# A change to a kernel

A Trainium2 kernel in Tile. Each change is traced through the code before it is run; then its result is given, and at the end why.

## The inputs

From the reference program:

~~~python
D_MODEL = 2048
BATCH = 1
SEQ = 256
DEPTH = 1
ATTN_HEADS = 8
ATTN_HEAD_DIM = 128
MOBA_BLOCK = 256
MOBA_TOPK = 3
MOBA_Q_CHUNK = 64
REL_BUCKETS = 32
REL_MAX_DIST = 128
RET_HEADS = 8
RET_KEY_DIM = 128
RET_VAL_DIM = 256
RET_CHUNK = 128
ROPE_BASE = 10000.0
FFN_DIM = 5632
CONV_WIDTH = 3
EPS = 1e-6
ATTN_WIDTH = ATTN_HEADS * ATTN_HEAD_DIM
RET_QK_WIDTH = RET_HEADS * RET_KEY_DIM
RET_V_WIDTH = RET_HEADS * RET_VAL_DIM
IN_SPLITS = (ATTN_WIDTH, ATTN_WIDTH, ATTN_WIDTH, RET_QK_WIDTH, RET_QK_WIDTH,
             RET_V_WIDTH, RET_V_WIDTH, D_MODEL, D_MODEL)
IN_WIDTH = sum(IN_SPLITS)
N_MOD = 6
kernel_name = "hybrid_moba_retention_block"
_drawn_inputs = setup_inputs
def setup_inputs(seed: int = 0) -> dict:
    key = jax.random.key(seed)
    ks = jax.random.split(key, 18)
    f32 = jnp.float32
    L = DEPTH
    def nrm(k, shape, scale):
        return jax.random.normal(k, shape, f32) * scale
    return {
        "x": nrm(ks[0], (BATCH, SEQ, D_MODEL), 1.0),
        "c": nrm(ks[1], (BATCH, D_MODEL), 1.0),
        "w_ada": nrm(ks[2], (L, D_MODEL, N_MOD * D_MODEL), D_MODEL ** -0.5),
        "b_ada": nrm(ks[3], (L, N_MOD * D_MODEL), 0.01),
        "norm1_g": 1.0 + nrm(ks[4], (L, D_MODEL), 0.02),
        "w_in": nrm(ks[5], (L, D_MODEL, IN_WIDTH), D_MODEL ** -0.5),
        "q_norm_g": 1.0 + nrm(ks[6], (L, ATTN_HEAD_DIM), 0.02),
        "k_norm_g": 1.0 + nrm(ks[7], (L, ATTN_HEAD_DIM), 0.02),
        "rel_bias": nrm(ks[8], (REL_BUCKETS, ATTN_HEADS), 0.3),
        "ret_norm_g": 1.0 + nrm(ks[9], (L, RET_V_WIDTH), 0.02),
        "w_attn_br": nrm(ks[10], (L, ATTN_WIDTH, D_MODEL), ATTN_WIDTH ** -0.5),
        "w_ret_br": nrm(ks[11], (L, RET_V_WIDTH, D_MODEL), RET_V_WIDTH ** -0.5),
        "w_o": nrm(ks[12], (L, D_MODEL, D_MODEL), D_MODEL ** -0.5),
        "norm2_g": 1.0 + nrm(ks[13], (L, D_MODEL), 0.02),
        "w_up": nrm(ks[14], (L, D_MODEL, 2 * FFN_DIM), D_MODEL ** -0.5),
        "conv_w": nrm(ks[15], (L, CONV_WIDTH, 2 * FFN_DIM), CONV_WIDTH ** -0.5),
        "conv_b": nrm(ks[16], (L, 2 * FFN_DIM), 0.01),
        "w_down": nrm(ks[17], (L, FFN_DIM, D_MODEL), FFN_DIM ** -0.5),
    }
def setup_inputs(seed=0):
    import zlib
    import numpy as np
    out = dict(_drawn_inputs(seed))
    spreads = {}
    factors = {'b_ada': 3.424,
     'norm1_g': 5.321,
     'q_norm_g': 8.0,
     'k_norm_g': 8.0,
     'rel_bias': 10.779,
     'ret_norm_g': 8.0,
     'norm2_g': 14.28,
     'conv_b': 33.289}
    for name, (base, spread) in spreads.items():
        noise = np.random.default_rng([zlib.crc32(name.encode()), seed]).standard_normal(out[name].shape)
        drawn = base * np.exp(spread * noise) if base else spread * noise
        out[name] = __import__('jax').numpy.asarray(drawn.astype(out[name].dtype))
    for name, factor in factors.items():
        out[name] = (out[name] * factor).astype(out[name].dtype)
    return out
~~~

## The kernel

This version passes the check below.

~~~python
import math
from contextlib import ExitStack
import numpy as np
import concourse.bass as bass
import concourse.tile as tile
from concourse import mybir
from concourse.masks import make_identity
from concourse._compat import with_exitstack
F32 = mybir.dt.float32
F32R = mybir.dt.float32r
AF = mybir.ActivationFunctionType
ALU = mybir.AluOpType
AX = mybir.AxisListType
P = 128
D = 2048
S = 256
KC = D // P
HEADS = 8
FFN = 5632
FT = FFN // P
NADA = 6 * D // P
EPS = 1e-6
NG = 6
NB = 512
STEPS = ((0, 3), (3, 6), (6, 11))
K2 = STEPS[-1][1]
ADA_FIRST = 0.75
ADA_RATE = 0.46
ADA_LAST = 0.38
SIDE_AHEAD = 150
FH = FT // 2
MASKED = -1e30
C_BADA = 0
C_G1 = C_BADA + NADA
C_G2 = C_G1 + KC
C_GR = C_G2 + KC
C_CW = C_GR + KC
C_CB = C_CW + 2 * FT * 3
C_GQ = C_CB + 2 * FT
C_GK = C_GQ + 1
N_SMALL = C_GK + 1
class Side:
    def __init__(self, tc, width):
        self.tc = tc
        self.width, self.active, self.queue = width, [], []
        self.paced, self.rate, self.due = None, 0.0, 0.0
    def add(self, gen):
        self.queue.append(gen)
    def pace(self, gen, rate):
        self.paced, self.rate, self.due = gen, rate, 0.0
    def until(self, done):
        while self.paced is not None and not done():
            if next(self.paced, self) is self:
                self.paced = None
    def pump(self, n=1.0):
        while len(self.active) < self.width and self.queue:
            self.active.append([self.queue.pop(0), 0])
        for e in list(self.active):
            e[1] -= n
            if e[1] <= 0:
                with self.tc.high_priority(offset=SIDE_AHEAD):
                    e[1] = next(e[0], None)
                if e[1] is None:
                    self.active.remove(e)
        self.due += self.rate * n
        while self.paced is not None and self.due >= 1:
            self.due -= 1
            next(self.paced, None)
    def drain(self):
        while self.active or self.queue:
            self.pump()
@with_exitstack
def block_kernel(ctx, tc, a, out):
    nc = tc.nc
    cpool = ctx.enter_context(tc.tile_pool(name="cpool", bufs=1))
    upool = ctx.enter_context(tc.tile_pool(name="upool", bufs=46))
    wpool = ctx.enter_context(tc.tile_pool(name="wpool", bufs=4))
    tpool = ctx.enter_context(tc.tile_pool(name="tpool", bufs=6))
    spool = ctx.enter_context(tc.tile_pool(name="spool", bufs=12))
    psum = ctx.enter_context(tc.tile_pool(name="psum", bufs=8, space=bass.MemoryType.PSUM))
    dpool = ctx.enter_context(tc.tile_pool(name="dpool", bufs=1, space=bass.MemoryType.DRAM))
    side = Side(tc, 2)
    def unit(name, dt=F32, shape=(P, 2, S)):
        return upool.tile(list(shape), dt, tag="u", name=name)
    def tmp(name, shape=(P, S), dt=F32):
        return tpool.tile(list(shape), dt, tag="t", name=name)
    def small(name, w):
        return spool.tile([P, w], F32, tag="s", name=name)
    def bank(name):
        return psum.tile([P, 512], F32, tag="ps", name=name)
    c4 = tmp("c4", (4, 512))
    nc.sync.dma_start(c4, a["c"].rearrange("o (p n) -> (o p) n", p=4))
    sm = cpool.tile([P, N_SMALL], F32, name="sm")
    nc.scalar.dma_start(sm[:, :C_CW], a["small"][:, :C_CW])
    xT = cpool.tile([P, KC, S], F32, tag="x", name="xT")
    for q in range(4):
        nc.sync.dma_start(xT[:, 4 * q:4 * q + 4, :], a["xT"][:, 4 * q:4 * q + 4, :])
    ones = cpool.tile([P, P], F32, name="ones")
    nc.vector.memset(ones, 1.0)
    ident = cpool.tile([P, P], F32, name="ident")
    make_identity(nc, ident)
    eps = cpool.tile([P, 1], F32, name="eps")
    nc.vector.memset(eps, EPS)
    parts = cpool.tile([P, NADA, 2], F32, name="parts")
    mod = cpool.tile([P, NADA], F32, name="mod")
    def split(hi, lo, src):
        nc.scalar.copy(hi, src)
        nc.vector.tensor_tensor(lo, src, hi.bitcast(F32), op=ALU.subtract)
    def row_selectors(name, rows, first, n):
        t = tmp(name, (rows, n, P), F32R)
        nc.scalar.copy(t, ident[:rows, first:first + n].unsqueeze(2).to_broadcast([rows, n, P]))
        return t
    warm = small("warm", 1)
    nc.scalar.activation(warm, eps, AF.Silu)
    crow = cpool.tile([P, D], F32, name="crow")
    sel4 = row_selectors("sel4", 4, 0, 4)
    c4h = tmp("c4h", (4, 512), F32R)
    c4l = tmp("c4l", (4, 512), F32R)
    split(c4h, c4l, c4)
    for q in range(4):
        ps = bank(f"c_{q}")
        nc.tensor.matmul(ps, sel4[:, q], c4h, start=True, stop=False)
        nc.tensor.matmul(ps, sel4[:, q], c4l, start=False, stop=True)
        nc.scalar.activation(crow[:, q * 512:(q + 1) * 512], ps, AF.Silu)
    def chunk(dram, c0, w):
        return dram[c0 * P:(c0 + w) * P].rearrange("(p c) -> p c", p=P)
    def load_split(src, w, name):
        raw = wpool.tile([P, 1024], F32, tag="raw", name=f"raw_{name}", bufs=9)
        nc.sync.dma_start(raw[:, :w], src)
        hi = wpool.tile([P, 1024], F32R, tag="hi", name=f"hi_{name}")
        lo = wpool.tile([P, 1024], F32R, tag="lo", name=f"lo_{name}")
        split(hi[:, :w], lo[:, :w], raw[:, :w])
        return hi, lo
    def ada(jt, pin=False):
        for h in range(2):
            t = wpool.tile([P, 1024], F32, tag="raw", name=f"ada_{jt}_{h}", bufs=9)
            nc.sync.dma_start(t, a["w_ada"][jt, h])
            ins = nc.vector.scalar_tensor_tensor(t, t, 1.0, crow[:, h * 1024:(h + 1) * 1024],
                                                 op0=ALU.mult, op1=ALU.mult, accum_out=parts[:, jt, h:h + 1])
            if pin:
                tc.keep_in_program_order(ins)
            yield
    def mods_of(eng, j0, n):
        m = mod[:, j0:j0 + n]
        eng.tensor_tensor(m, parts[:, j0:j0 + n, 0], parts[:, j0:j0 + n, 1], op=ALU.add)
        eng.tensor_tensor(m, m, sm[:, C_BADA + j0:C_BADA + j0 + n], op=ALU.add)
    def scales_of(eng, j0, n, g_col):
        m = mod[:, j0:j0 + n]
        eng.tensor_scalar_add(m, m, 1.0)
        eng.tensor_tensor(m, m, sm[:, g_col:g_col + n], op=ALU.mult)
    def tok(act, part, t):
        return act[part][:, t * P:(t + 1) * P]
    def row_chunk(ps, hi, lo, acts, k0, n, m):
        def one(t, k, part, w, first, last):
            nc.tensor.matmul(ps[t], tok(acts[k0 + k], part, t), w[:, k * NB:(k + 1) * NB], start=first, stop=last)
        order = []
        if k0 + m == n:
            for t in range(2):
                order += [(t, k, part, hi) for k in range(m) for part in range(2)] + [(t, k, 0, lo) for k in range(m)]
        else:
            order += [(t, k, part, hi) for k in range(m) for t in range(2) for part in range(2)]
            order += [(t, k, 0, lo) for k in range(m) for t in range(2)]
        for i, (t, k, part, w) in enumerate(order):
            left = [o for o in order[i + 1:] if o[0] == t]
            one(t, k, part, w, k0 + k == 0 and part == 0 and w is hi, k0 + m == n and not left)
    def row_block(dram, acts, name):
        ps = [bank(f"{name}_{t}") for t in range(2)]
        n = len(acts)
        for k0 in range(0, n, 2):
            m = min(2, n - k0)
            hi, lo = load_split(chunk(dram, k0 * NB, m * NB), m * NB, f"{name}_{k0}")
            row_chunk(ps, hi, lo, acts, k0, n, m)
            side.pump(m / 2)
        return ps
    def rstd_of(dst, src, scale):
        nc.scalar.activation(dst, src, AF.Sqrt, bias=eps[:dst.shape[0]], scale=scale)
        nc.vector.reciprocal(dst, dst)
    sums = []
    for q in range(8):
        sq = tmp(f"sq1_{q}", (P, 2, S))
        xq = xT[:, 2 * q:2 * q + 2, :]
        if q == 7:
            nc.vector.tensor_tensor(sq, xq, xq, op=ALU.mult)
        else:
            nc.scalar.activation(sq, xq, AF.Square)
        if q > 1:
            nc.vector.tensor_tensor(sq, sq, sums.pop(0), op=ALU.add)
        sums.append(sq)
    nc.vector.tensor_tensor(sums[1], sums[0], sums[1], op=ALU.add)
    nc.scalar.activation(warm, crow[:, D - 1:], AF.Sqrt, bias=eps, scale=0.0)
    stat = bank("stat1")
    for k in range(2):
        nc.tensor.matmul(stat[:, :S], ones, sums[1][:, k, :], start=(k == 0), stop=(k == 1))
    rstd = cpool.tile([P, S], F32, name="rstd")
    h1 = []
    def norm_tile(k):
        eng = nc.vector if k < 2 else nc.gpsimd
        mods_of(eng, KC + k, 1)
        mods_of(eng, k, 1)
        scales_of(eng, KC + k, 1, C_G1 + k)
        t = tmp(f"ht_{k}")
        eng.tensor_tensor(t, xT[:, k, :], rstd, op=ALU.mult)
        nc.scalar.activation(t, t, AF.Identity, bias=mod[:, k:k + 1], scale=mod[:, KC + k:KC + k + 1])
        h = unit(f"h1_{k}", F32R)
        split(h[:, 0], h[:, 1], t)
        return h[:, 0], h[:, 1]
    def modulated():
        for k in range(KC):
            yield from ada(KC + k, pin=(k == 0))
            yield from ada(k, pin=(k == 0))
            h1.append(norm_tile(k))
    side.pace(modulated(), ADA_FIRST)
    for _ in range(2):
        next(side.paced)
    rstd_of(rstd, stat[:, :S], 1.0 / D)
    acc = [[None, None] for _ in range(2 * NG)]
    for step, (ka, kb) in enumerate(STEPS):
        for g in range(NG):
            banks = [[bank(f"g{step}_{g}_{j}_{t}") for t in range(2)] for j in range(2)]
            for k in range(ka, kb):
                side.until(lambda: len(h1) > k)
                hi, lo = load_split(a["w_g"][k, g], 1024, f"g_{g}_{k}")
                for part, w in ((0, hi), (1, hi), (0, lo)):
                    for t in range(2):
                        for j in range(2):
                            nc.tensor.matmul(banks[j][t], tok(h1[k], part, t), w[:, j * NB:(j + 1) * NB],
                                             start=(k == ka and part == 0 and w is hi),
                                             stop=(k == kb - 1 and w is lo))
                side.pump()
            for j in range(2):
                for t in range(2):
                    n = 2 * g + j
                    if step == 0:
                        acc[n][t] = unit(f"acc_{n}_{t}", shape=(P, NB))
                        nc.scalar.copy(acc[n][t], banks[j][t])
                    elif j == 0:
                        e = tmp(f"ev{step}_{n}_{t}", (P, NB))
                        nc.scalar.copy(e, banks[j][t])
                        nc.gpsimd.tensor_tensor(acc[n][t], acc[n][t], e, op=ALU.add)
                    else:
                        nc.vector.tensor_tensor(acc[n][t], banks[j][t], acc[n][t], op=ALU.add)
    side.until(lambda: len(h1) == KC)
    mods = [2 * KC]
    def rest_of_mod():
        for jt in range(2 * KC, 6 * KC):
            yield from ada(jt, pin=True)
            if jt % KC == KC - 1:
                j0 = jt + 1 - KC
                mods_of(nc.gpsimd, j0, KC)
                if j0 == 4 * KC:
                    scales_of(nc.gpsimd, j0, KC, C_G2)
            mods[0] = jt + 1
    def finish_block(n):
        ps = row_block(a["w_pair"][n], h1[K2:], f"fp_{n}")
        for t in range(2):
            nc.vector.tensor_tensor(acc[n][t], ps[t], acc[n][t], op=ALU.add)
        return acc[n]
    x2 = cpool.tile([P, 2, D], F32, tag="x", name="x2")
    cosT = cpool.tile([P, 2, P // 2], F32, name="cosT")
    sinT = cpool.tile([P, 2, P], F32, name="sinT")
    for dst, src in ((sm[:, C_CW:], a["small"][:, C_CW:]), (cosT.rearrange("p t d -> p (t d)"), a["cos"]),
                     (sinT.rearrange("p t d -> p (t d)"), a["sin"]), (x2[:, 0], a["x"][0]), (x2[:, 1], a["x"][1])):
        nc.gpsimd.tensor_copy(dst[:, :1], acc[0][0][:, :1])
        nc.sync.dma_start(dst, src)
    def heads_of(n, name, scale=None):
        us = []
        for i in range(2):
            pt = bank(f"{name}_t{n}_{i}")
            for j in range(2):
                for t in range(2):
                    s = slice((2 * i + j) * P, (2 * i + j + 1) * P)
                    nc.tensor.transpose(pt[:, (2 * j + t) * P:(2 * j + t + 1) * P], acc[n][t][:, s], ident)
            u = unit(f"{name}_{n}_{i}", shape=(P, NB))
            if scale is None:
                nc.scalar.copy(u, pt)
            else:
                nc.scalar.activation(u, pt, AF.Copy, scale=scale)
            us.append(u)
        return us
    heads = 2 * HEADS
    ssq1 = cpool.tile([P, 2, heads], F32, name="ssq1")
    gg = cpool.tile([P, 1], F32, name="gg")
    qT, kT = [None] * 4, [None] * 4
    def query_heads(n):
        for t in range(2):
            sq = tmp(f"qksq_{n}_{t}", (P, NB))
            nc.scalar.activation(sq, acc[n][t], AF.Square)
            nc.vector.tensor_reduce(ssq1[:, t, 4 * n:4 * n + 4], sq.rearrange("p (h d) -> p h d", d=P), axis=AX.X,
                                    op=ALU.add)
        yield 1
        if n < 2:
            qT[2 * n:2 * n + 2] = heads_of(n, "q")
            yield 1
    def key_scales():
        rstd_of(ssq1.rearrange("p t h -> p (t h)"), ssq1.rearrange("p t h -> p (t h)"), 1.0 / P)
        nc.vector.scalar_tensor_tensor(gg, sm[:, C_GQ:C_GQ + 1], P ** -0.5, sm[:, C_GK:C_GK + 1],
                                       op0=ALU.mult, op1=ALU.mult)
        for n in range(2, 4):
            for t in range(2):
                k = acc[n][t].rearrange("p (h d) -> p h d", d=P)
                nc.gpsimd.tensor_tensor(k, k, ssq1[:, t, 4 * n:4 * n + 4].unsqueeze(2).to_broadcast([P, 4, P]),
                                        op=ALU.mult)
        yield 3
        for n in range(2, 4):
            kT[2 * n - 4:2 * n - 2] = heads_of(n, "k", gg)
            yield 1
    for n in range(4):
        finish_block(n)
        side.add(query_heads(n))
    side.drain()
    rel = cpool.tile([32, HEADS], F32, name="rel")
    nc.sync.dma_start(rel, a["rel_bias"])
    onehot = tmp("onehot", (32, 383))
    nc.sync.dma_start(onehot, a["onehot"])
    maskrow = tmp("maskrow", (HEADS, 383))
    nc.sync.dma_start(maskrow, a["maskrow"])
    bdram = dpool.tile([HEADS, 383], F32, name="bdram")
    def bias_rows():
        psr = bank("psr")
        nc.tensor.matmul(psr[:HEADS, :383], rel, onehot, start=True, stop=True)
        brow = tmp("brow", (HEADS, 383))
        nc.vector.tensor_tensor(brow, psr[:HEADS, :383], maskrow, op=ALU.add)
        nc.sync.dma_start(bdram, brow)
        yield 1
    def bias_of(h):
        t = tmp(f"brev_{h}", (P, S))
        row = bdram[h:h + 1, :]
        nc.sync.dma_start(t, bass.AP(tensor=row.tensor, offset=row.offset, ap=[[1, P], [1, S]]))
        u = cpool.tile([P, 384], F32, tag="bd", name=f"bias_{h}", bufs=3)
        nc.gpsimd.tensor_copy(u[:, P:], t[:, ::-1])
        nc.gpsimd.tensor_copy(u[:, :P], t[:, P - 1::-1])
        return u
    def value_block(dram, name):
        ps = row_block(dram, h1, name)
        us = [unit(f"{name}_u{i}") for i in range(2)]
        for t in range(2):
            for i in range(2):
                nc.scalar.copy(us[i][:, t, :], ps[t][:, i * S:(i + 1) * S])
        return us
    side.add(bias_rows())
    side.add(key_scales())
    side.pace(rest_of_mod(), ADA_RATE)
    va = []
    for b in range(2):
        va += value_block(a["w_va"][b], f"va{b}")
    side.drain()
    yaT = [None] * HEADS
    biases = {}
    def attention(h):
        bias = biases.pop(h)
        if h + 2 < HEADS:
            biases[h + 2] = bias_of(h + 2)
        ps = bank(f"sc_{h}")
        q, k = (u[h // 2][:, (h % 2) * S:(h % 2 + 1) * S] for u in (qT, kT))
        nc.tensor.matmul(ps[:, 0:P], q[:, 0:P], k[:, 0:P], start=True, stop=True)
        nc.tensor.matmul(ps[:, P:384], q[:, P:S], k, start=True, stop=True)
        lg = tmp(f"lg_{h}", (P, 384))
        mx = small(f"mx_{h}", 2)
        sums = small(f"sums_{h}", 2)
        spans = (slice(0, P), slice(P, 384))
        for t, s in enumerate(spans):
            nc.vector.scalar_tensor_tensor(lg[:, s], ps[:, s], ssq1[:, t, h:h + 1], bias[:, s],
                                           op0=ALU.mult, op1=ALU.add)
            nc.vector.tensor_reduce(mx[:, t:t + 1], lg[:, s], axis=AX.X, op=ALU.max, negate=True)
            nc.scalar.activation(lg[:, s], lg[:, s], AF.Exp, bias=mx[:, t:t + 1], accum_out=sums[:, t:t + 1])
        rs = small(f"rsum_{h}", 2)
        nc.vector.reciprocal(rs, sums)
        for t, s in enumerate(spans):
            nc.gpsimd.tensor_scalar_mul(lg[:, s], lg[:, s], rs[:, t:t + 1])
        yield 6
        pt = bank(f"pt_{h}")
        for i in range(3):
            nc.tensor.transpose(pt[:, i * P:(i + 1) * P], lg[:, i * P:(i + 1) * P], ident)
        pts = tmp(f"pts_{h}", (P, 384))
        nc.scalar.copy(pts, pt[:, :384])
        yield 2
        v = va[h // 2]
        hs = slice((h % 2) * P, (h % 2 + 1) * P)
        po = bank(f"po_{h}")
        nc.tensor.matmul(po[:, :S], v[:, 0, hs], pts[:, 0:S], start=True, stop=False)
        nc.tensor.matmul(po[:, P:S], v[:, 1, hs], pts[:, S:384], start=False, stop=True)
        y = unit(f"yaT_{h}", F32R)
        split(y[:, 0], y[:, 1], po[:, :S])
        yaT[h] = (y[:, 0], y[:, 1])
        yield 1
    for h in range(2):
        biases[h] = bias_of(h)
    for h in range(HEADS):
        side.add(attention(h))
    turned = Side(tc, 1)
    qrT, krT = [None] * 4, [None] * 4
    def rotated(n):
        for t in range(2):
            x = acc[n][t]
            xs = x.rearrange("p (h s d) -> p h s d", s=2, d=P // 2)
            x8 = x.rearrange("p (a d) -> p a d", d=P // 2)
            sw = tmp(f"sw_{n}_{t}", (P, 4, 2, P // 2))
            sn = sinT[:, t].rearrange("p (s d) -> p s d", s=2)
            for s in range(2):
                nc.gpsimd.tensor_tensor(sw[:, :, s], xs[:, :, 1 - s], sn[:, s].unsqueeze(1).to_broadcast([P, 4, P // 2]),
                                        op=ALU.mult)
            nc.gpsimd.tensor_tensor(x8, x8, cosT[:, t].unsqueeze(1).to_broadcast([P, 8, P // 2]), op=ALU.mult)
            nc.gpsimd.tensor_tensor(x8, x8, sw.rearrange("p h s d -> p (h s) d"), op=ALU.add)
        yield 6
        dst = qrT if n < 6 else krT
        dst[2 * (n % 2):2 * (n % 2) + 2] = heads_of(n, "r")
        yield 1
    side.width = 3
    for n in range(4, 8):
        finish_block(n)
        side.queue.insert(0, rotated(n))
    for n in range(8, 12):
        for u in finish_block(n):
            nc.scalar.activation(u, u, AF.Silu)
    yrT = [None] * KC
    decays = {}
    def decay_of(h):
        t = cpool.tile([P, 384], F32, tag="bd", name=f"dec_{h}", bufs=3)
        nc.sync.dma_start(t, a["decay"][h])
        return t
    def retention(h, v):
        if h == 0:
            decays[0] = decay_of(0)
        dec = decays.pop(h)
        if h + 1 < HEADS:
            decays[h + 1] = decay_of(h + 1)
        q, k = (u[h // 2][:, (h % 2) * S:(h % 2 + 1) * S] for u in (qrT, krT))
        sg = [u[:, (h % 2) * S:(h % 2 + 1) * S] for u in acc[8 + h // 2]]
        ps = bank(f"rs_{h}")
        nc.tensor.matmul(ps[:, 0:S], k[:, 0:P], q, start=True, stop=True)
        nc.tensor.matmul(ps[:, S:384], k[:, P:S], q[:, P:S], start=True, stop=True)
        st = tmp(f"st_{h}", (P, 384))
        nc.vector.tensor_tensor(st, ps[:, :384], dec, op=ALU.mult)
        yield 1
        py = bank(f"py_{h}")
        nc.tensor.matmul(py[:, 0:S], st[:, 0:P], v[:, 0], start=True, stop=True)
        nc.tensor.matmul(py[:, S:512], st[:, P:S], v[:, 0], start=True, stop=False)
        nc.tensor.matmul(py[:, S:512], st[:, S:384], v[:, 1], start=False, stop=True)
        mv = small(f"mv_{h}", 4)
        yn = tmp(f"yn_{h}", (P, 2, S))
        for t in range(2):
            bs = small(f"bs_{h}_{t}", 6)
            nc.vector.bn_stats(bs, py[:, t * S:(t + 1) * S])
            nc.vector.bn_aggr(mv[:, 2 * t:2 * t + 2], bs)
            nc.vector.scalar_tensor_tensor(yn[:, t], py[:, t * S:(t + 1) * S], mv[:, 2 * t:2 * t + 1], sg[t],
                                           op0=ALU.subtract, op1=ALU.mult)
        rs = small(f"rrs_{h}", 2)
        nc.scalar.activation(rs, mv.rearrange("p (t s) -> p t s", s=2)[:, :, 1], AF.Sqrt, bias=eps)
        nc.vector.reciprocal(rs, rs)
        for t in range(2):
            nc.scalar.activation(yn[:, t], yn[:, t], AF.Copy, scale=rs[:, t:t + 1])
        yield 3
        pt = bank(f"rpt_{h}")
        for e in range(2):
            for t in range(2):
                nc.tensor.transpose(pt[:, (2 * e + t) * P:(2 * e + t + 1) * P], yn[:, t, e * P:(e + 1) * P], ident)
        for e in range(2):
            p = pt[:, e * S:(e + 1) * S]
            g = sm[:, C_GR + 2 * h + e:C_GR + 2 * h + e + 1]
            y = unit(f"yrT_{h}_{e}", F32R)
            nc.scalar.activation(y[:, 0], p, AF.Copy, scale=g)
            nc.vector.scalar_tensor_tensor(y[:, 1], p, g, y[:, 0].bitcast(F32), op0=ALU.mult, op1=ALU.subtract)
            yrT[2 * h + e] = (y[:, 0], y[:, 1])
        yield 1
    side.width = 2
    for b in range(4):
        vr = value_block(a["w_vr"][b], f"vr{b}")
        for i in range(2):
            side.add(retention(2 * b + i, vr[i]))
    merged = []
    for n in range(4):
        ya = row_block(a["w_attn_br"][n], yaT, f"ya_{n}")
        ga = row_block(a["w_col"][n], h1, f"ga_{n}")
        ms = []
        for t in range(2):
            sg = tmp(f"sga_{n}_{t}", (P, NB))
            nc.scalar.activation(sg, ga[t], AF.Sigmoid)
            m = unit(f"m_{n}_{t}", shape=(P, NB))
            nc.vector.tensor_tensor(m, ya[t], sg, op=ALU.mult)
            ms.append(m)
        merged.append(ms)
    side.drain()
    def pair_bank(name, us, i):
        pt = bank(name)
        for j in range(2):
            for t in range(2):
                s = slice((2 * i + j) * P, (2 * i + j + 1) * P)
                nc.tensor.transpose(pt[:, (2 * j + t) * P:(2 * j + t + 1) * P], us[t][:, s], ident)
        return pt
    def pair_acts(name, src):
        hi, lo = (unit(f"{name}_{w}", F32R, (P, NB)) for w in "hl")
        split(hi, lo, src)
        return [(hi[:, j * S:(j + 1) * S], lo[:, j * S:(j + 1) * S]) for j in range(2)]
    mT = [None] * KC
    def turn_merged(n):
        yield 1
        for i in range(2):
            mT[4 * n + 2 * i:4 * n + 2 * i + 2] = pair_acts(f"mT_{n}_{i}", pair_bank(f"mt_{n}_{i}", merged[n], i))
        yield 1
    for n in range(4):
        yr = row_block(a["w_ret_br"][n], yrT, f"yr_{n}")
        gb = row_block(a["w_col"][4 + n], h1, f"gb_{n}")
        for t in range(2):
            sg = tmp(f"sgb_{n}_{t}", (P, NB))
            nc.scalar.activation(sg, gb[t], AF.Sigmoid)
            nc.vector.tensor_tensor(sg, yr[t], sg, op=ALU.mult)
            nc.vector.tensor_tensor(merged[n][t], sg, merged[n][t], op=ALU.add)
        side.add(turn_merged(n))
    side.drain()
    gdram = [dpool.tile([KC, P], F32, name=f"gdram_{i}") for i in range(2)]
    def gate_rows(i, j0):
        pt = bank(f"grow_{i}")
        nc.tensor.transpose(pt[:KC, :P], mod[:, j0:j0 + KC], ident)
        r = tmp(f"grow_{i}", (KC, P))
        nc.scalar.copy(r, pt[:KC, :P])
        nc.sync.dma_start(gdram[i], r)
        us = []
        for b in range(4):
            u = unit(f"gate{i}_{b}", shape=(P, NB))
            src = gdram[i][4 * b:4 * b + 1, :]
            nc.sync.dma_start(u, bass.AP(tensor=src.tensor, offset=src.offset, ap=[[0, P], [1, NB]]))
            us.append(u)
        return us
    side.until(lambda: mods[0] >= 3 * KC)
    gate1 = gate_rows(0, 2 * KC)
    ssq2 = small("ssq2", 8)
    nc.scalar.activation(warm, sg[:, :1], AF.Sqrt, bias=eps, scale=0.0)
    for n in range(4):
        o = row_block(a["w_o"][n], mT, f"o_{n}")
        for t in range(2):
            xn = x2[:, t, n * NB:(n + 1) * NB]
            y = tmp(f"og_{n}_{t}", (P, NB))
            nc.vector.tensor_tensor(y, o[t], gate1[n], op=ALU.mult)
            nc.vector.tensor_tensor(xn, xn, y, op=ALU.add)
            nc.scalar.activation(y, xn, AF.Square, accum_out=ssq2[:, 4 * t + n:4 * t + n + 1])
    side.until(lambda: mods[0] >= 5 * KC)
    rstd2 = small("rstd2", 2)
    nc.vector.tensor_reduce(rstd2, ssq2.rearrange("p (t n) -> p t n", n=4), axis=AX.X, op=ALU.add)
    rstd_of(rstd2, rstd2, 1.0 / D)
    h2 = []
    for n in range(4):
        xs = []
        for t in range(2):
            y = tmp(f"xn_{n}_{t}", (P, NB))
            nc.vector.tensor_scalar_mul(y, x2[:, t, n * NB:(n + 1) * NB], rstd2[:, t:t + 1])
            xs.append(y)
        for i in range(2):
            pt = pair_bank(f"xt_{n}_{i}", xs, i)
            y = tmp(f"ht2_{n}_{i}", (P, NB))
            for j in range(2):
                k = 4 * n + 2 * i + j
                nc.scalar.activation(y[:, j * S:(j + 1) * S], pt[:, j * S:(j + 1) * S], AF.Identity,
                                     bias=mod[:, 3 * KC + k:3 * KC + k + 1], scale=mod[:, 4 * KC + k:4 * KC + k + 1])
            h2 += pair_acts(f"h2_{n}_{i}", y)
    side.rate = ADA_LAST
    def hidden(b, us, gT):
        cvs = []
        for i in range(2):
            pt = pair_bank(f"ut_{b}_{i}", us, i)
            cv = tmp(f"cv_{b}_{i}", (P, 2, S))
            for j in range(2):
                n = i * FT + 2 * b + j
                p = pt[:, j * S:(j + 1) * S]
                w = [sm[:, C_CW + 3 * n + q:C_CW + 3 * n + q + 1] for q in range(3)]
                nc.scalar.activation(cv[:, j], p, AF.Identity, bias=sm[:, C_CB + n:C_CB + n + 1], scale=w[2])
                nc.vector.scalar_tensor_tensor(cv[:, j, 1:], p[:, :S - 1], w[1], cv[:, j, 1:], op0=ALU.mult, op1=ALU.add)
                nc.vector.scalar_tensor_tensor(cv[:, j, 2:], p[:, :S - 2], w[0], cv[:, j, 2:], op0=ALU.mult, op1=ALU.add)
            cvs.append(cv)
        yield 1
        nc.scalar.activation(cvs[1], cvs[1], AF.Silu)
        nc.gpsimd.tensor_tensor(cvs[0], cvs[0], cvs[1], op=ALU.mult)
        yield 1
        gT += pair_acts(f"gT_{b}", cvs[0].rearrange("p a t -> p (a t)"))
        yield 1
    side.width = 3
    gate2 = None
    for half in range(2):
        gT = []
        for b in range(half * FH // 2, half * FH // 2 + FH // 2):
            ps = row_block(a["w_up"][b], h2, f"up_{b}")
            us = []
            for t in range(2):
                u = tmp(f"u_{b}_{t}", (P, NB))
                nc.scalar.copy(u, ps[t])
                us.append(u)
            side.add(hidden(b, us, gT))
        side.drain()
        if half == 0:
            side.until(lambda: mods[0] == 6 * KC)
            gate2 = gate_rows(1, 5 * KC)
        for n in range(4):
            o = row_block(a["w_down"][half, n], gT, f"dn_{half}_{n}")
            for t in range(2):
                xn = x2[:, t, n * NB:(n + 1) * NB]
                y = tmp(f"dg_{half}_{n}_{t}", (P, NB))
                nc.vector.tensor_tensor(y, o[t], gate2[n], op=ALU.mult)
                if half == 0:
                    nc.gpsimd.tensor_tensor(xn, xn, y, op=ALU.add)
                else:
                    nc.vector.tensor_tensor(y, xn, y, op=ALU.add)
                    nc.scalar.dma_start(out[t * P:(t + 1) * P, n * NB:(n + 1) * NB], y)
def _tables():
    f32 = np.float32
    half = P // 2
    freqs = np.power(f32(10000.0), -np.arange(half, dtype=f32) / f32(half)).astype(f32)
    ang = np.arange(S, dtype=f32)[:, None] * freqs[None, :]
    cos, sin = np.cos(ang).astype(f32), np.sin(ang).astype(f32)
    gamma = np.log1p(-np.power(2.0, -5.0 - np.arange(HEADS)))
    diff = np.arange(S)[None, :] - np.arange(P)[:, None]
    dec = np.where(diff >= 0, np.exp(gamma[:, None, None] * np.maximum(diff, 0)), 0.0) * P ** -0.5
    dec = np.concatenate([dec, dec[:, :, :P]], axis=2)
    dist = np.arange(383) - 127
    n = np.maximum(dist, 0)
    nf = np.maximum(n, 1).astype(f32)
    large = 16 + (np.log(nf / f32(16)) / f32(math.log(8.0)) * f32(16)).astype(np.int32)
    bucket = np.where(n < 16, n, np.minimum(large, 31))
    onehot = (np.arange(32)[:, None] == bucket[None, :]) & (dist >= 0)[None, :]
    mask = np.broadcast_to(np.where(dist >= 0, 0.0, MASKED), (HEADS, 383))
    return {
        "cos": _halves(cos),
        "sin": _halves(np.concatenate([-sin, sin], axis=1)),
        "decay": np.ascontiguousarray(dec.astype(f32)),
        "onehot": np.ascontiguousarray(onehot.astype(f32)),
        "maskrow": np.ascontiguousarray(mask.astype(f32)),
    }
def _halves(v):
    return np.ascontiguousarray(v.reshape(2, P, -1).transpose(1, 0, 2).reshape(P, -1).astype(np.float32))
def _chunks(w):
    n, k, c = w.shape
    w = w.reshape(n, k // P, P, c).transpose(0, 2, 1, 3).reshape(n, P, -1)
    cuts = range(0, w.shape[2], 1024)
    return np.ascontiguousarray(np.concatenate([w[:, :, i:i + 1024].reshape(n, -1) for i in cuts], axis=1))
def _tiles(w, width):
    k, n = w.shape
    return w.reshape(k, n // width, width).transpose(1, 0, 2)
def _cols(v):
    return np.asarray(v).reshape(-1, P).T
def kernel(x, c, w_ada, b_ada, norm1_g, w_in, q_norm_g, k_norm_g, rel_bias, ret_norm_g, w_attn_br, w_ret_br,
           w_o, norm2_g, w_up, conv_w, conv_b, w_down):
    import concourse.bacc as bacc
    from concourse.bass_utils import run_bass_kernel_spmd
    (x, c, w_ada, b_ada, norm1_g, w_in, q_norm_g, k_norm_g, rel_bias, ret_norm_g, w_attn_br, w_ret_br, w_o,
     norm2_g, w_up, conv_w, conv_b, w_down) = (np.asarray(v) for v in (
         x, c, w_ada, b_ada, norm1_g, w_in, q_norm_g, k_norm_g, rel_bias, ret_norm_g, w_attn_br, w_ret_br, w_o,
         norm2_g, w_up, conv_w, conv_b, w_down))
    wi = w_in[0]
    wg = np.concatenate([wi[:, 0:2048], wi[:, 3072:5120], wi[:, 7168:9216]], axis=1)
    arrays = {
        "xT": np.ascontiguousarray(x[0].T.reshape(KC, P, S).transpose(1, 0, 2)),
        "x": np.ascontiguousarray(x[0].reshape(2, P, D)),
        "c": np.ascontiguousarray(c),
        "small": np.ascontiguousarray(np.concatenate([
            _cols(b_ada[0]), _cols(norm1_g[0]), _cols(norm2_g[0]), _cols(ret_norm_g[0]),
            conv_w[0].reshape(3, 2 * FT, P).transpose(2, 1, 0).reshape(P, -1), _cols(conv_b[0]),
            _cols(q_norm_g[0]), _cols(k_norm_g[0])], axis=1)),
        "w_ada": np.ascontiguousarray(
            w_ada[0].T.reshape(NADA, P, 2, 1024).transpose(0, 2, 1, 3)),
        "w_g": np.ascontiguousarray(wg[:K2 * P].reshape(K2, P, NG, 1024).transpose(0, 2, 1, 3)),
        "w_pair": _chunks(_tiles(wg[K2 * P:], NB)),
        "w_va": _chunks(_tiles(wi[:, 2048:3072], NB)),
        "w_vr": _chunks(_tiles(wi[:, 5120:7168], NB)),
        "w_col": _chunks(_tiles(wi[:, 9216:], NB)),
        "rel_bias": np.ascontiguousarray(rel_bias),
        "w_attn_br": _chunks(_tiles(w_attn_br[0], NB)),
        "w_ret_br": _chunks(_tiles(w_ret_br[0], NB)),
        "w_o": _chunks(_tiles(w_o[0], NB)),
        "w_up": _chunks(w_up[0].reshape(D, 2, FT // 2, 2 * P).transpose(2, 0, 1, 3).reshape(FT // 2, D, NB)),
        "w_down": np.stack([_chunks(_tiles(w_down[0][i * FH * P:(i + 1) * FH * P], NB)) for i in range(2)]),
        **_tables(),
    }
    nc = bacc.Bacc("TRN2", target_bir_lowering=False, num_devices=1)
    aps = {n: nc.dram_tensor(f"in_{n}", v.shape, mybir.dt.from_np(v.dtype), kind="ExternalInput").ap()
           for n, v in arrays.items()}
    out = nc.dram_tensor("out", (S, D), F32, kind="ExternalOutput").ap()
    with tile.TileContext(nc, schedule_with_timeline_sim=True) as tc:
        block_kernel(tc, aps, out)
    r = run_bass_kernel_spmd(nc, [{f"in_{n}": v for n, v in arrays.items()}], core_ids=[0])
    return np.ascontiguousarray(r.results[0]["out"])[None]
~~~

## The check

Each version is built for the chip and then run in the instruction-level simulator with its race detector on. The run must end, and the outputs must be finite and agree with the reference within bounds. A version can fail by a data race, a semaphore race, a deadlock, NaN or inf, wrong values, a read of memory that it has not written, or a refusal by the build. The simulator fills memory that was never written with NaN and refuses most reads of bytes that still belong to an earlier tile. Tile gives a tile its slot at its first write; tiles of one tag take their slots in the order in which the code first writes them, while other ready work may be reordered; a deadlock over slots is found when the kernel is built. The race detector takes semaphore waits and drains, with what follows from them, as order. Queue order serves between TensorE's matmuls and transposes, except in the row-tile case below; on another engine it does not order a compute instruction's write after an earlier compute instruction's read, whatever the distance. It also counts as data races, when nothing orders them, two engines on one PSUM bank and 32-partition quadrant, reads included; two matmuls from different row tiles of one tiling mode into one bank and quadrant; and two Pool instructions in which different Q7 cores both read or both write the same 16 partitions, the cores being counted from each operand's start partition. A wait on an engine's compute instruction covers its earlier compute instructions. Most reads of SBUF or PSUM bytes last written under another tensor's name are refused, padding included.

## Change 1, to the kernel above

~~~diff
--- before.py
+++ after.py
@@ -24,6 +24,7 @@
 NB = 512
 STEPS = ((0, 3), (3, 6), (6, 11))
 K2 = STEPS[-1][1]
+PLAIN = 2
 ADA_FIRST = 0.75
 ADA_RATE = 0.46
 ADA_LAST = 0.38
@@ -92,17 +93,18 @@
     nc.sync.dma_start(c4, a["c"].rearrange("o (p n) -> (o p) n", p=4))
     sm = cpool.tile([P, N_SMALL], F32, name="sm")
     nc.scalar.dma_start(sm[:, :C_CW], a["small"][:, :C_CW])
-    xT = cpool.tile([P, KC, S], F32, tag="x", name="xT")
-    for q in range(4):
-        nc.sync.dma_start(xT[:, 4 * q:4 * q + 4, :], a["xT"][:, 4 * q:4 * q + 4, :])
-    ones = cpool.tile([P, P], F32, name="ones")
-    nc.vector.memset(ones, 1.0)
+    x2 = cpool.tile([P, 2, D], F32, tag="x", name="x2")
+    for t in range(2):
+        for q in range(2):
+            nc.sync.dma_start(x2[:, t, q * 1024:(q + 1) * 1024], a["x"][t, :, q * 1024:(q + 1) * 1024])
     ident = cpool.tile([P, P], F32, name="ident")
     make_identity(nc, ident)
     eps = cpool.tile([P, 1], F32, name="eps")
     nc.vector.memset(eps, EPS)
     parts = cpool.tile([P, NADA, 2], F32, name="parts")
     mod = cpool.tile([P, NADA], F32, name="mod")
+    for j0 in (KC, 4 * KC):
+        nc.gpsimd.tensor_scalar_add(sm[:, C_BADA + j0:C_BADA + j0 + KC], sm[:, C_BADA + j0:C_BADA + j0 + KC], 1.0)
     def split(hi, lo, src):
         nc.scalar.copy(hi, src)
         nc.vector.tensor_tensor(lo, src, hi.bitcast(F32), op=ALU.subtract)
@@ -124,30 +126,28 @@
         nc.scalar.activation(crow[:, q * 512:(q + 1) * 512], ps, AF.Silu)
     def chunk(dram, c0, w):
         return dram[c0 * P:(c0 + w) * P].rearrange("(p c) -> p c", p=P)
-    def load_split(src, w, name):
+    def load(src, w, name):
         raw = wpool.tile([P, 1024], F32, tag="raw", name=f"raw_{name}", bufs=9)
         nc.sync.dma_start(raw[:, :w], src)
+        return raw
+    def load_split(src, w, name):
+        raw = load(src, w, name)
         hi = wpool.tile([P, 1024], F32R, tag="hi", name=f"hi_{name}")
         lo = wpool.tile([P, 1024], F32R, tag="lo", name=f"lo_{name}")
         split(hi[:, :w], lo[:, :w], raw[:, :w])
         return hi, lo
-    def ada(jt, pin=False):
+    def ada(jt):
         for h in range(2):
             t = wpool.tile([P, 1024], F32, tag="raw", name=f"ada_{jt}_{h}", bufs=9)
             nc.sync.dma_start(t, a["w_ada"][jt, h])
-            ins = nc.vector.scalar_tensor_tensor(t, t, 1.0, crow[:, h * 1024:(h + 1) * 1024],
-                                                 op0=ALU.mult, op1=ALU.mult, accum_out=parts[:, jt, h:h + 1])
-            if pin:
-                tc.keep_in_program_order(ins)
+            tc.keep_in_program_order(nc.vector.scalar_tensor_tensor(
+                t, t, 1.0, crow[:, h * 1024:(h + 1) * 1024], op0=ALU.mult, op1=ALU.mult,
+                accum_out=parts[:, jt, h:h + 1]))
             yield
     def mods_of(eng, j0, n):
         m = mod[:, j0:j0 + n]
         eng.tensor_tensor(m, parts[:, j0:j0 + n, 0], parts[:, j0:j0 + n, 1], op=ALU.add)
         eng.tensor_tensor(m, m, sm[:, C_BADA + j0:C_BADA + j0 + n], op=ALU.add)
-    def scales_of(eng, j0, n, g_col):
-        m = mod[:, j0:j0 + n]
-        eng.tensor_scalar_add(m, m, 1.0)
-        eng.tensor_tensor(m, m, sm[:, g_col:g_col + n], op=ALU.mult)
     def tok(act, part, t):
         return act[part][:, t * P:(t + 1) * P]
     def row_chunk(ps, hi, lo, acts, k0, n, m):
@@ -175,91 +175,123 @@
     def rstd_of(dst, src, scale):
         nc.scalar.activation(dst, src, AF.Sqrt, bias=eps[:dst.shape[0]], scale=scale)
         nc.vector.reciprocal(dst, dst)
-    sums = []
-    for q in range(8):
-        sq = tmp(f"sq1_{q}", (P, 2, S))
-        xq = xT[:, 2 * q:2 * q + 2, :]
-        if q == 7:
-            nc.vector.tensor_tensor(sq, xq, xq, op=ALU.mult)
-        else:
-            nc.scalar.activation(sq, xq, AF.Square)
-        if q > 1:
-            nc.vector.tensor_tensor(sq, sq, sums.pop(0), op=ALU.add)
-        sums.append(sq)
-    nc.vector.tensor_tensor(sums[1], sums[0], sums[1], op=ALU.add)
+    ssq0 = small("ssq0", 8)
+    for t in range(2):
+        for q in range(4):
+            sq = tmp(f"sq1_{t}_{q}", (P, NB))
+            xq = x2[:, t, q * NB:(q + 1) * NB]
+            at = ssq0[:, 4 * t + q:4 * t + q + 1]
+            if t == 0:
+                nc.scalar.activation(sq, xq, AF.Square, accum_out=at)
+            else:
+                nc.vector.scalar_tensor_tensor(sq, xq, 1.0, xq, op0=ALU.mult, op1=ALU.mult, accum_out=at)
     nc.scalar.activation(warm, crow[:, D - 1:], AF.Sqrt, bias=eps, scale=0.0)
-    stat = bank("stat1")
-    for k in range(2):
-        nc.tensor.matmul(stat[:, :S], ones, sums[1][:, k, :], start=(k == 0), stop=(k == 1))
-    rstd = cpool.tile([P, S], F32, name="rstd")
     h1 = []
+    turned = []
+    plain = unit("h1_plain")
+    mod6 = mod.rearrange("p (i k) -> p i k", k=KC)
+    parts6 = parts.rearrange("p (i k) h -> p i k h", k=KC)
+    bada6 = sm[:, C_BADA:C_BADA + NADA].rearrange("p (i k) -> p i k", k=KC)
     def norm_tile(k):
-        eng = nc.vector if k < 2 else nc.gpsimd
-        mods_of(eng, KC + k, 1)
-        mods_of(eng, k, 1)
-        scales_of(eng, KC + k, 1, C_G1 + k)
-        t = tmp(f"ht_{k}")
-        eng.tensor_tensor(t, xT[:, k, :], rstd, op=ALU.mult)
-        nc.scalar.activation(t, t, AF.Identity, bias=mod[:, k:k + 1], scale=mod[:, KC + k:KC + k + 1])
+        m = mod6[:, 0:2, k]
+        pin = tc.keep_in_program_order
+        pin(nc.vector.tensor_tensor(m, parts6[:, 0:2, k, 0], parts6[:, 0:2, k, 1], op=ALU.add))
+        pin(nc.vector.tensor_tensor(m, m, bada6[:, 0:2, k], op=ALU.add))
+        scale = mod6[:, 1, k:k + 1]
+        pin(nc.vector.tensor_tensor(scale, scale, sm[:, C_G1 + k:C_G1 + k + 1], op=ALU.mult))
+        t = plain[:, k] if k < PLAIN else tmp(f"ht_{k}")
+        nc.scalar.activation(t, turned[k // 2][:, k % 2 * S:(k % 2 + 1) * S], AF.Identity,
+                             bias=mod6[:, 0, k:k + 1], scale=mod6[:, 1, k:k + 1])
         h = unit(f"h1_{k}", F32R)
         split(h[:, 0], h[:, 1], t)
         return h[:, 0], h[:, 1]
     def modulated():
         for k in range(KC):
-            yield from ada(KC + k, pin=(k == 0))
-            yield from ada(k, pin=(k == 0))
+            yield from ada(KC + k)
+            yield from ada(k)
             h1.append(norm_tile(k))
+            if k in (5, 9):
+                turn_x(k // 4 + 1)
     side.pace(modulated(), ADA_FIRST)
     for _ in range(2):
         next(side.paced)
-    rstd_of(rstd, stat[:, :S], 1.0 / D)
-    acc = [[None, None] for _ in range(2 * NG)]
-    for step, (ka, kb) in enumerate(STEPS):
-        for g in range(NG):
-            banks = [[bank(f"g{step}_{g}_{j}_{t}") for t in range(2)] for j in range(2)]
-            for k in range(ka, kb):
-                side.until(lambda: len(h1) > k)
-                hi, lo = load_split(a["w_g"][k, g], 1024, f"g_{g}_{k}")
-                for part, w in ((0, hi), (1, hi), (0, lo)):
-                    for t in range(2):
-                        for j in range(2):
-                            nc.tensor.matmul(banks[j][t], tok(h1[k], part, t), w[:, j * NB:(j + 1) * NB],
-                                             start=(k == ka and part == 0 and w is hi),
-                                             stop=(k == kb - 1 and w is lo))
-                side.pump()
+    rstd = small("rstd", 2)
+    nc.vector.tensor_reduce(rstd, ssq0.rearrange("p (t n) -> p t n", n=4), axis=AX.X, op=ALU.add)
+    rstd_of(rstd, rstd, 1.0 / D)
+    def turn_x(q):
+        xs = []
+        for t in range(2):
+            xs.append(tmp(f"xn1_{q}_{t}", (P, NB)))
+            nc.scalar.activation(xs[t], x2[:, t, q * NB:(q + 1) * NB], AF.Copy, scale=rstd[:, t:t + 1])
+        for i in range(2):
+            pt = bank(f"xn_t{q}_{i}")
             for j in range(2):
                 for t in range(2):
-                    n = 2 * g + j
-                    if step == 0:
-                        acc[n][t] = unit(f"acc_{n}_{t}", shape=(P, NB))
-                        nc.scalar.copy(acc[n][t], banks[j][t])
-                    elif j == 0:
-                        e = tmp(f"ev{step}_{n}_{t}", (P, NB))
-                        nc.scalar.copy(e, banks[j][t])
-                        nc.gpsimd.tensor_tensor(acc[n][t], acc[n][t], e, op=ALU.add)
-                    else:
-                        nc.vector.tensor_tensor(acc[n][t], banks[j][t], acc[n][t], op=ALU.add)
+                    s = slice((2 * i + j) * P, (2 * i + j + 1) * P)
+                    nc.tensor.transpose(pt[:, (2 * j + t) * P:(2 * j + t + 1) * P], xs[t][:, s], ident)
+            turned.append(unit(f"xnT_{q}_{i}", shape=(P, NB)))
+            nc.scalar.copy(turned[-1], pt)
+    for q in range(2):
+        turn_x(q)
+    acc = [[None, None] for _ in range(2 * NG)]
+    def g_chunk(banks, g, k, first, last):
+        side.until(lambda: len(h1) > k)
+        if k < PLAIN:
+            raw = load(a["w_g"][k, g], 1024, f"g_{g}_{k}")
+            for t in range(2):
+                for j in range(2):
+                    nc.tensor.matmul(banks[j][t], plain[:, k, t * P:(t + 1) * P], raw[:, j * NB:(j + 1) * NB],
+                                     start=first, stop=last)
+        else:
+            hi, lo = load_split(a["w_g"][k, g], 1024, f"g_{g}_{k}")
+            for part, w in ((0, hi), (1, hi), (0, lo)):
+                for t in range(2):
+                    for j in range(2):
+                        nc.tensor.matmul(banks[j][t], tok(h1[k], part, t), w[:, j * NB:(j + 1) * NB],
+                                         start=(first and part == 0 and w is hi), stop=(last and w is lo))
+        side.pump()
+    def g_out(step, g, banks):
+        for j in range(2):
+            for t in range(2):
+                n = 2 * g + j
+                if step == 0:
+                    acc[n][t] = unit(f"acc_{n}_{t}", shape=(P, NB))
+                    nc.scalar.copy(acc[n][t], banks[j][t])
+                elif j == 0:
+                    e = tmp(f"ev{step}_{n}_{t}", (P, NB))
+                    nc.scalar.copy(e, banks[j][t])
+                    nc.gpsimd.tensor_tensor(acc[n][t], acc[n][t], e, op=ALU.add)
+                else:
+                    nc.vector.tensor_tensor(acc[n][t], banks[j][t], acc[n][t], op=ALU.add)
+    for step, (ka, kb) in enumerate(STEPS):
+        for gs in ((0, 1), (2,), (3,), (4,), (5,)) if step == 0 else tuple((g,) for g in range(NG)):
+            banks = {g: [[bank(f"g{step}_{g}_{j}_{t}") for t in range(2)] for j in range(2)] for g in gs}
+            for k in range(ka, kb):
+                for g in gs:
+                    g_chunk(banks[g], g, k, k == ka, k == kb - 1)
+                    if k == kb - 1:
+                        g_out(step, g, banks[g])
     side.until(lambda: len(h1) == KC)
     mods = [2 * KC]
     def rest_of_mod():
         for jt in range(2 * KC, 6 * KC):
-            yield from ada(jt, pin=True)
+            yield from ada(jt)
             if jt % KC == KC - 1:
                 j0 = jt + 1 - KC
                 mods_of(nc.gpsimd, j0, KC)
                 if j0 == 4 * KC:
-                    scales_of(nc.gpsimd, j0, KC, C_G2)
+                    m = mod[:, j0:j0 + KC]
+                    nc.gpsimd.tensor_tensor(m, m, sm[:, C_G2:C_G2 + KC], op=ALU.mult)
             mods[0] = jt + 1
     def finish_block(n):
         ps = row_block(a["w_pair"][n], h1[K2:], f"fp_{n}")
         for t in range(2):
             nc.vector.tensor_tensor(acc[n][t], ps[t], acc[n][t], op=ALU.add)
         return acc[n]
-    x2 = cpool.tile([P, 2, D], F32, tag="x", name="x2")
     cosT = cpool.tile([P, 2, P // 2], F32, name="cosT")
     sinT = cpool.tile([P, 2, P], F32, name="sinT")
     for dst, src in ((sm[:, C_CW:], a["small"][:, C_CW:]), (cosT.rearrange("p t d -> p (t d)"), a["cos"]),
-                     (sinT.rearrange("p t d -> p (t d)"), a["sin"]), (x2[:, 0], a["x"][0]), (x2[:, 1], a["x"][1])):
+                     (sinT.rearrange("p t d -> p (t d)"), a["sin"])):
         nc.gpsimd.tensor_copy(dst[:, :1], acc[0][0][:, :1])
         nc.sync.dma_start(dst, src)
     def heads_of(n, name, scale=None):
@@ -387,7 +419,6 @@
         biases[h] = bias_of(h)
     for h in range(HEADS):
         side.add(attention(h))
-    turned = Side(tc, 1)
     qrT, krT = [None] * 4, [None] * 4
     def rotated(n):
         for t in range(2):
@@ -646,7 +677,6 @@
     wi = w_in[0]
     wg = np.concatenate([wi[:, 0:2048], wi[:, 3072:5120], wi[:, 7168:9216]], axis=1)
     arrays = {
-        "xT": np.ascontiguousarray(x[0].T.reshape(KC, P, S).transpose(1, 0, 2)),
         "x": np.ascontiguousarray(x[0].reshape(2, P, D)),
         "c": np.ascontiguousarray(c),
         "small": np.ascontiguousarray(np.concatenate([
~~~

### Trace

1. Inventory in diff order.
 - `PLAIN = 2` is new.
 - The `xT` and `ones` tiles go. `x2` (cpool tag `x`) is loaded at the start by four DMAs. `nc.gpsimd.tensor_scalar_add` adds 1.0 to columns 16:32 and 64:80 of `sm`.
 - `load` is split out of `load_split` (tag `raw`, bufs 9). `ada` always pins, and `scales_of` goes.
 - Statistics move from a matmul with `ones` to `accum_out` columns in `ssq0` (tag `s`). `rstd` becomes `[P, 2]` in `spool`. New names are `turned`, `plain`, `mod6`, `parts6` and `bada6`.
 - `norm_tile` reads `turned`. `turn_x` uses tag `t`, two banks and two units per call. `g_chunk` and `g_out` replace the inline loop, and step 0 takes groups (0, 1) together.
 - `rest_of_mod` scales inline. The later `x2` tile and its two loads go, as do `turned = Side(tc, 1)` and the host array `xT`.

2. Who writes `x2` before its first read? With t, q in {0, 1}, the slices `x2[:, t, q*1024:(q+1)*1024]` cover all 2 x 2048 columns. `a["x"]` has shape (2, 128, 2048), so each source is [128, 1024]. `x2` is now the only tile of tag `x`, and its later users (`w_o`, `x2 * rstd2`, `w_down`) read the same name. Nothing modifies it before the `w_o` stage. Closed.

3. Are any removed names still read? `ones` served only `stat`, `xT` served only the norm, and `scales_of` had two callers, both rewritten. The old later `turned = Side(tc, 1)` would have rebound the list, but that line is deleted. Closed.

4. Is the bias offset right? `C_BADA` is 0, so j0 = 16 and j0 = 64 touch 16:32 and 64:80, both inside the `[:, :C_CW]` load that precedes them. The result is mod = (parts sum + b + 1) * g. This equals the former (sum + b + 1) * g for rows 16..31 with `C_G1` and rows 64..79 with `C_G2`. Shift rows 0..15 and 48..63 and gate rows 32..47 and 80..95 stay untouched. The add is SBUF to SBUF on Pool, in place, from partition 0, so each core keeps its own partitions.

5. Views. `mod6[:, 0:2, k]` at k = 5 names columns 5 and 21. `parts6[:, 0:2, 5, 0]` names parts 5 and 21, half 0, and `bada6[:, 0:2, 5]` names the same biases. `ada(21)` and `ada(5)` both precede `norm_tile(5)`. The scale column 21 is multiplied by `C_G1 + 5`, and bias column 5 is left alone. All operands are [P, 2] or [P, 1]. Tile orders the vector writes before the ScalarE read.

6. Statistics. `at` takes columns 4t + q, which are 0..7, and all eight are written. The vector form has two SBUF inputs, both starting at partition 0, so the quadrant hazard described by the Trainium skill in "VectorE: DVE Perf Modes" does not arise. The reduce over `(t n)` gives [P, 2], and scale 1/2048 matches the mean over D. Tokens lie on partitions, so `scale=rstd[:, t:t+1]` is the right broadcast. The value is finite because of `eps`.

7. Do the transposes match `turned[k // 2]`? For q = 1, i = 1, j = 0, the source columns of `xs[t]` are 256:384, absolute 768:896, which is k = 6. The list index is 2q + i = 3 = 6 // 2. The destination columns t*128 start at 0 = (6 % 2)*S. For k = 15: q = 3, i = 1, j = 1, index 7, offset 256. Correct.

8. Is `turned` long enough at each read? Two `next` calls only issue the two halves of `ada(16)`, and then `turn_x(0)` and `turn_x(1)` give indices 0..3, good for k up to 7. After k = 5, 5 // 4 + 1 = 2 adds indices 4 and 5 for k = 8..11. After k = 9, 9 // 4 + 1 = 3 adds 6 and 7 for k = 12..15. `turn_x` is defined before any of these calls.

9. PSUM slots. Groups (0, 1) hold 2 x 4 = 8 banks, the whole pool. Could `turn_x` ask for a bank meanwhile and wait on a group that itself waits? `h1[0]` arrives at next number 5, `h1[1]` at 9, `h1[2]` at 13. The six pumps at rate 0.75 carry the count only to 14. `turn_x(2)` needs number 25, which falls after this pair. From g = 2 onward a group holds 4 banks, so two more can come from earlier released groups. The initial `xn_t` banks free after their copies, which depend only on earlier work. No cycle appears.

10. Accumulation flags. For g = 0, k = 0 the four F32 matmuls carry `start=True`, one per bank. At k = 1 both flags are false. At k = 2 the F32R path has `first` false and sets stop on `lo`. `first` is never true twice for a bank. In steps 1 and 2, ka is 3 and 6, so the split path alone runs and starts on part 0 with `hi`. `g_out` follows the last chunk of its own group. Groups 0 and 1 use different banks, so neither a clear nor an evacuation touches the other's.

11. Operand legality of the plain path. `plain[:, k, t*P:(t+1)*P]` is [128, 128] F32 and `raw[:, j*NB:(j+1)*NB]` is [128, 512] F32. The Trainium skill, "TensorE: Matmul & The Clock Gate", allows 512 moving columns for all dtypes. The output is one 2 KiB bank. Mixing F32 and F32R instructions in one group still adds fp32 values in PSUM. `plain[:, 0]` and `plain[:, 1]` are written in `norm_tile(0)` and `norm_tile(1)`, and `until(len(h1) > k)` puts these before the reads. The product uses full weights, so no `lo` term is missing. Later users still get split `h1[0]` and `h1[1]`.

12. Unit slots, 46. At worst in step 0 or later, 24 acc + 16 h1 + `plain` + three live `xnT` is 44. After step 0 `plain` has no reader, and the `xnT` units end with k = 15. Holding a Python reference does not keep a slot, because 16 + 24 + 8 heads already exceeds 46 in the passing version while `acc` is still held. Later stages see the old population.

13. Other tags. `t` has 6: `turn_x` holds two, `ht_k` one, and each `sq1` ends with its own instruction. `s` has 12: `warm`, `ssq0` and `rstd` make three, and attention adds three per head with few in flight. The `raw` order follows the trace, and every release depends on work traced earlier.

14. Can the new pins close a cycle? The pinned vector operations depend on earlier DMAs, `crow`, `sm` and earlier pinned ones. None waits on a later instruction, so an order equal to program order is always satisfiable. The body of `keep_in_program_order` is not printed, so nothing further rests on it.

15. Forecast. No fault was met. The riskiest new access is `turn_x`'s bank request while the paired groups occupy all eight banks. It closes with `if k in (5, 9)`, reached only after the pair has been evacuated. The next riskiest is the mixed F32 and F32R group, closed by its single `start` per bank. The version should pass.

Verdict before the run: it passes the check (chance of passing: 86 in 100).

### Result

The version passed the check. It also gave the right result on a Trainium2 chip.

## Why change 1 passed

A near version deadlocked:

~~~text
DeadlockException: Deadlock detected!
Tile xn_t1_0_223 (needed by I-224, InstMatmult from kernel.py::231) is waiting for a slot of tag 'ps' of pool 'psum' (bufs=8); all of that tag's slots are held by g0_0_0_0_167, g0_0_0_1_168, g0_0_1_0_169, g0_0_1_1_170, g0_1_0_0_171, g0_1_0_1_172, g0_1_1_0_173, g0_1_1_1_174.
Tile ada_4_1_450 (needed by I-451, InstDMACopy from kernel.py::142) is waiting for a slot of tag 'raw' of pool 'wpool' (bufs=9); all of that tag's slots are held by ada_19_0_269, ada_20_0_393, ada_20_1_402, raw_g_2_0_331, raw_g_2_1_340, raw_g_3_0_379, raw_g_3_1_396, raw_g_4_0_438, raw_g_4_1_444.
[cut]
~~~

From that version to this one:

~~~diff
--- before.py
+++ after.py
@@ -211,5 +211,5 @@
             yield from ada(k)
             h1.append(norm_tile(k))
-            if k % 4 == 1 and k < 13:
+            if k in (5, 9):
                 turn_x(k // 4 + 1)
     side.pace(modulated(), ADA_FIRST)
@@ -232,5 +232,6 @@
             turned.append(unit(f"xnT_{q}_{i}", shape=(P, NB)))
             nc.scalar.copy(turned[-1], pt)
-    turn_x(0)
+    for q in range(2):
+        turn_x(q)
     acc = [[None, None] for _ in range(2 * NG)]
     def g_chunk(banks, g, k, first, last):
~~~

The weakest place is PSUM in step 0. With `gs` = (0, 1) the pair opens 2 x 4 = 8 banks, all of `bufs=8`, and holds them until `g_out` after k = 2. `for q in range(2): turn_x(q)` asks for its four banks before the pair's first write, and they free after the copies into `xnT` units. That supplies `turned` 0 to 3, enough for k up to 7. The next call, behind `if k in (5, 9)`, comes at generator step 25, while the pair's code ends at step 14.

The near version ran `turn_x(1)` after `norm_tile(1)`, at step 9, inside the wait for k = 1. Its message shows it: `xn_t1_0` waits for tag `ps`, held by the eight `g0_0` and `g0_1` banks. Those need the k = 2 matmuls, which need `h1_2`. Likely the circle closes through tag `u`: `xnT_1_0` must be first written before `h1_2`, yet its copy needs the blocked bank. The message is cut, so this link is inferred. The rule, slots taken at first write and in code order within a tag, comes from the check's text; the full pool comes from the message.

The trace in hindsight. The forecast was right. Step 9 decided it: it counted eight banks for the pair, `h1[2]` at step 13, a last count of 14, and `turn_x(2)` at 25; all recount correctly. It did not say what would tie a blocked transpose to the pair, the order of tag `u`. Step 12 is false in "24 acc + 16 h1 + `plain` + three live `xnT` is 44": those never coincide. Three `xnT` units are live after `turn_x(3)`, with 10 `h1` units, so 37; at the last `h1` unit one is live, so 41. Both fit in 46. Step 14 rested on the body of `keep_in_program_order`, which is not printed. The result settles that doubt for the build, and the chip's right result settles the group mixing F32 and F32R in step 11.

To carry over. When groups sharing the whole PSUM pool are interleaved with a paced generator, find the generator step at which each new bank request is traced, and check that none falls between the group's first write and its evacuation if a later input of that group is ordered behind it by another tag.
